# A change to a kernel

A Trainium2 kernel in raw Bass. Each change is traced through the code before it is run; then its result is given, and at the end why.

## The inputs

From the reference program:

~~~python
D_MODEL = 2048
BATCH = 1
SEQ = 256
DEPTH = 2
MIX_WIDTH = 2048
CONV_WIDTH = 1024
CONV_KERNEL = 31
MOBA_HEADS = 8
MOBA_HEAD_DIM = 128
MOBA_WIDTH = MOBA_HEADS * MOBA_HEAD_DIM
MOBA_BLOCK = 256
MOBA_TOPK = 3
MOBA_QCHUNK = 32
EVEN_IN = 3 * CONV_WIDTH + 4 * MOBA_WIDTH
DSA_HEADS = 16
DSA_HEAD_DIM = 128
DSA_WIDTH = DSA_HEADS * DSA_HEAD_DIM
Q_LORA = 512
KV_LORA = 256
IDX_HEADS = 16
IDX_DIM = 64
DSA_TOPK_MAX = 256
DSA_QCHUNK = 128
ODD_IN = Q_LORA + KV_LORA + IDX_DIM + IDX_HEADS + DSA_WIDTH
N_EVEN = (DEPTH + 1) // 2
N_ODD = DEPTH // 2
EPS = 1e-6
DEPTH_2 = 1
CHUNK = 64
GDN_HEAD_DIM = 128
GDN_WIDTH = D_MODEL // 2
GDN_HEADS = GDN_WIDTH // GDN_HEAD_DIM
SC_WIDTH = D_MODEL - GDN_WIDTH
GDN_CONV = 4
SC_CONV = 3
FFN_CONV = 3
N_MEM = 256
XATTN_HEADS = 4
XATTN_HEAD_DIM = D_MODEL // XATTN_HEADS
D_FF = ((8 * D_MODEL // 3 + 255) // 256) * 256
N_MIX_IN = 4 * GDN_WIDTH + 2 * GDN_HEADS + 3 * SC_WIDTH
_drawn_inputs = setup_inputs
def setup_inputs(seed=0):
    out = dict(first_inputs(seed))
    for name, value in second_inputs(seed + 1).items():
        if name != "x":
            out[name + "_2"] = value
    return out
def setup_inputs(seed=0):
    import zlib
    import numpy as np
    out = dict(_drawn_inputs(seed))
    spreads = {}
    factors = {'even_norm': 7.387,
     'even_b_glu': 8.0,
     'even_b_dw': 5.939,
     'even_conv_ln_g': 8.0,
     'even_conv_ln_b': 8.0,
     'even_b_pw': 6.928,
     'odd_norm': 4.069,
     'odd_q_norm': 5.566,
     'odd_kv_norm': 8.0,
     'odd_ik_ln_g': 5.506,
     'odd_ik_ln_b': 6.53,
     'mix_norm_2': 3.703,
     'gdn_out_norm_2': 34.821,
     'xattn_norm_2': 8.0,
     'mem_norm_2': 8.0,
     'ffn_norm_2': 21.149,
     'final_norm_2': 7.853}
    for name, (base, spread) in spreads.items():
        noise = np.random.default_rng([zlib.crc32(name.encode()), seed]).standard_normal(out[name].shape)
        drawn = base * np.exp(spread * noise) if base else spread * noise
        out[name] = jnp.asarray(drawn.astype(out[name].dtype))
    for name, factor in factors.items():
        out[name] = (out[name] * factor).astype(out[name].dtype)
    return out
~~~

## The kernel

This version passes the check below. Parts that the changes do not touch are left out, as marked.

~~~python
from contextlib import ExitStack, contextmanager
import numpy as np
import concourse.bass as bass
from concourse import mybir
F32 = mybir.dt.float32
F32R = mybir.dt.float32r
ACT = mybir.ActivationFunctionType
ALU = mybir.AluOpType
AX_X = mybir.AxisListType.X
P = 128
T = 256
TT = T // P
# ... lines 13 to 16 left out
CW = 1024
CT = CW // P
TAPS = 31
# ... lines 20 to 28 left out
CHUNK = 64
# ... lines 30 to 43 left out
ACC = 2
STG = 4
PAD = 4
class Seg:
    def __init__(self, name, units, kt, staged=False, wide=False):
        self.name, self.units, self.kt, self.staged, self.wide = name, units, kt, staged, wide
        self.paired = staged or name in ("e_k", "e_q", "o_iq", "o_q", "g_c", "x_q", "x_k")
# ... lines 51 to 53 left out
def segments():
    s = [Seg("e_gt", 8, 16), Seg("e_val", 8, 16, True), Seg("e_k", 8, 16),
         Seg("e_q", 8, 16), Seg("e_v", 8, 16, wide=True), Seg("e_bgate", 8, 16),
# ... lines 57 to 67 left out
    for g in s:
        g.n0, g.s0, g.c0, g.d0, g.f0, g.w0 = n, st, c, paired, f, w
# ... lines 70 to 77 left out
class Chain:
    def __init__(self, eng, sem):
        self.eng, self.sem, self.n, self.reg = eng, sem, 0, None
# ... lines 81 to 87 left out
    def loop(self, first, end, step):
        n0 = self.n
        with self.eng.Fori(first, end) as i:
            self.reg = (i - first) * step if step else None
# ... lines 92 to 94 left out
        self.n = n0 + step * (end - first)
def param_rows(a):
    def row(x):
        return x.rearrange("a (m p) -> (a m) p", p=P)
    tables = [[("even_norm", row(a["even_norm"])), ("b_glu", row(a["even_b_glu"])), ("b_dw", row(a["even_b_dw"])),
# ... lines 100 to 108 left out
    dw = a["even_w_dw"].rearrange("a j (m p) -> (a j m) p", p=P)
    tables += [[("dw", dw[0:P])], [("dw_rest", dw[P:TAPS * CT])]]
# ... lines 111 to 120 left out
class Steps:
    def __init__(self):
        self.count, self.place, self.order = {}, {}, []
        add = self.add
# ... lines 125 to 135 left out
        both, first, second = (0, 1), (0,), (1,)
        for t in range(TT):
            for eng, name, halves in (("pe", "gram", both), ("dve", "a_t", both), ("pe", "a_turn", both),
                                      ("dve", "attn", first), ("dve", "low", first), ("dve", "attn", second),
                                      ("dve", "low", second), ("pe", "pow2", both), ("dve", "aoff", both),
                                      ("act", "pow2_c", both), ("pe", "kv_turn", first), ("pe", "pow4", both),
                                      ("dve", "kv_scale", first), ("act", "pow4_c", both), ("dve", "inv2", both),
# ... lines 143 to 169 left out
        self.place[name, key] = (eng, self.count[eng])
        self.order.append((eng, name, key))
    def of(self, eng, first=0):
        return [(name, key) for e, name, key in self.order if e == eng][first:]
def build(nc, a, out):
    S = segments()
    order = list(S.values())
    loads, COL, TABLES = param_rows(a)
    base = (nc.sbuf_base + 31) // 32 * 32
    at = [0]
    def place(name, shape, dt=F32, off=None):
        size = int(np.prod(shape[1:])) * (2 if dt == mybir.dt.bfloat16 else 4)
        if off is None:
            off, at[0] = at[0], (at[0] + size + 31) // 32 * 32
        assert base + off + size <= nc.sbuf_usable_end, (name, base + off + size - nc.sbuf_usable_end)
        return nc.alloc_sbuf_tensor_at(name, shape, dt, offset=base + off)
    KB = 1024
    ring = [place(f"ring{i}", [P, KT, 2 * P]) for i in range(RING)]
    w_hi = place("w_hi", [P, WHL, KT, P], F32R)
    w_lo = place("w_lo", [P, WHL, KT, P], F32R)
    whi, wlo = [w_hi[:, i] for i in range(WHL)], [w_lo[:, i] for i in range(WHL)]
    def flat(ap):
        return ap.rearrange("p a t -> p (a t)")
    def chunk(slot, g):
        n = g.per_chunk * P
        return flat(ring[slot])[:, 0:g.kt * n].rearrange("p (k n) -> p k n", n=n)
    def quarter(w, g, k):
        return flat(w)[:, k * WIDE:(k + 1) * WIDE]
    x = place("x", [P, TT, D])
    H_OFF = at[0]
    h_cat = place("h_cat", [P, KT, 2, T], F32R)
    h_hi, h_lo = h_cat[:, :, 0, :], h_cat[:, :, 1, :]
    stage = place("stage", [P, STG, PAD + T])
    prm = place("prm", [P, TABLES * P])
    ident = place("ident", [P, P])
    ones = place("ones", [P, P])
    causal = place("causal", [P, TT, T])
    eps = place("eps", [P, 1])
    rstd = place("rstd", [P, T])
    part = place("part", [P, 2, TT, 4])
    root = place("root", [P, 2, TT])
    tok_rstd = place("tok_rstd", [P, TT])
    tok_rstd1 = place("tok_rstd1", [P, TT])
    XSQ = at[0]
    dump = place("dump", [P, 2, WIDE], mybir.dt.bfloat16, off=XSQ)
    xsq = place("xsq", [P, T])
    psq = place("psq", [P, T])
    SCR = at[0]
    at[0] += 8 * KB + 256
    AR = at[0]
    xs = place("xs", [P, 2, TT, WIDE], off=SCR)
    rows = place("rows", [P, TABLES, P], off=AR + 8 * KB)
    sig = place("sig", [P, CT, T], off=AR)
    conv = place("conv", [P, CT, T], off=AR)
    ya = place("ya", [P, CT, T], off=AR)
    qe = place("qe", [P, HEADS, T], off=AR + 8 * KB)
    ke = place("ke", [P, HEADS, T], off=AR + 16 * KB)
    ag = place("ag", [P, CT, T], off=AR + 16 * KB)
    ve = place("ve", [P, TT, HEADS * P], off=AR + 24 * KB)
    u = place("u", [P, CT, TAPS - 1 + T], off=AR + 32 * KB)
    bg = place("bg", [P, HEADS, T], off=AR + 32 * KB)
    csq = place("csq", [P, CT, T], off=SCR)
    pe_p = place("pe_p", [P, 2, TT, T], off=SCR)
    pe_pt = place("pe_pt", [P, 2, TT, T], off=SCR + 4 * KB)
    p_third = place("p_third", [P, TT, T], off=XSQ)
    small = place("small", [P, 3, 8], off=SCR + 8 * KB)
    gate = place("gate", [P, DSA_HEADS, T], off=AR)
    qo = place("qo", [P, DSA_HEADS, T], off=AR + 16 * KB)
    ckv = place("ckv", [P, CKT, T], off=AR + 32 * KB)
    cq = place("cq", [P, QT, T], off=AR + 36 * KB)
    dbias = place("dbias", [P, TT, T], off=AR + 36 * KB)
    ik = place("ik", [P, T], off=AR + 40 * KB)
    iw = psq
    ikt = xsq
    osq = place("osq", [P, 6, T], off=SCR)
    orq = place("orq", [P, 2, T], off=SCR + 6 * KB)
    gain1 = place("gain1", [P, D], off=AR + 16 * KB)
    iwt = place("iwt", [P, TT, IDX_HEADS], off=SCR + 8 * KB + 64)
    cq_cat = place("cq_cat", [P, QT, 2, T], F32R, off=AR + 16 * KB)
    cq_hi, cq_lo = cq_cat[:, :, 0, :], cq_cat[:, :, 1, :]
    iq = place("iq", [P, 8, T], off=AR + 24 * KB)
    relu = place("relu", [P, 2, TT, T], off=SCR)
# ... lines 252 to 261 left out
    ysc = place("ysc", [P, CT, T], off=AR + 32 * KB)
# ... lines 263 to 268 left out
    for i, (name, k) in enumerate((("abt", TT * 16), ("beta", TT * GH), ("lg", TT * GH), ("at", TT * GH), ("sp", TT * GH),
# ... lines 270 to 279 left out
        tiles = {}
        for i, name in enumerate(tile_names):
            off = W_OFF + (hh * 16 + i) * 2 * KB if i < 16 else H_OFF + (hh * 4 + i - 16) * 2 * KB
            tiles[name] = place(f"g{hh}_{name}", [P, 4, P], off=off)
        tiles.update({k: tiles[v] for k, v in alias.items()})
        gt.append(tiles)
    state = place("state", [P, GH, P], off=H_OFF + 24 * KB)
    st_tmp = place("st_tmp", [P, GH, P], off=H_OFF + 28 * KB)
    l2 = place("l2", [P, 2, T], off=XSQ)
    o_tok = place("o_tok", [P, GH, P], off=XSQ)
    o_std = place("o_std", [P, 2, GH], off=SCR + 7488)
    memin = place("memin", [P, TT, D], off=AR)
    xv = place("xv", [P, TT, D], off=AR)
    xk = place("xk", [P, KT, T], off=AR + 16 * KB)
    xq = place("xq", [P, 2 * XT, T], off=AR + 32 * KB)
    act_cat = place("act_cat", [P, KT, 2, T], F32R, off=AR)
    act_hi, act_lo = act_cat[:, :, 0, :], act_cat[:, :, 1, :]
    cvg = place("cvg", [P, 2, T], off=AR + 32 * KB)
    cvu = place("cvu", [P, 2, T], off=AR + 34 * KB)
    fsg = place("fsg", [P, 2, T], off=AR + 36 * KB)
    fpr = place("fpr", [P, 2, T], off=AR + 38 * KB)
    gain_out = place("gain_out", [P, D], off=H_OFF)
    BODY0 = [0]
    for _, tiles in FFN_PARTS:
        BODY0.append(BODY0[-1] + tiles // 2)
    def p_slot(a_):
        return (a_ - A_ODD) % 3 if A_ODD <= a_ < A_X else a_ % 2
    def p_tile(a_):
        return p_third[:] if p_slot(a_) == 2 else pe_p[:, p_slot(a_)]
    ps = [nc.alloc_psum_tensor(f"ps{i}", [P, 512], F32) for i in range(8)]
    acc = ps[0:ACC]
    names = ["params_loaded", "tables_loaded", "tables_turned", "x_loaded0", "x_loaded1", "consts_ready", "rows_turned", "params_ready",
# ... lines 312 to 318 stand in the diff
             "idx_ready", "relu_ready", "idx_added", "top_ready", "ql_ready", "ql_drained", "vd_ready", "vd_drained",
             "qkv_silu", "masks_ready", "state_zero", "gdn_pe", "gdn_act", "gdn_dve", "gdn_loaded",
             "mem_loaded", "mem_scaled", "ffn_silu", "ffn_prod", "act_ready",
             "act_chain", "dve_chain", "pool_chain"]
    sem = {n: nc.alloc_semaphore(n) for n in names}
    uk_loaded = [nc.alloc_semaphore(f"uk_loaded{i}") for i in range(UKS)]
    uv_loaded = [nc.alloc_semaphore(f"uv_loaded{i}") for i in range(UVS)]
    loaded = [nc.alloc_semaphore(f"ring_loaded{i}") for i in range(RING)]
    extra = {S["o_small"].c0 + 3: 2, S["g_ab"].c0: 1}
    seg_of_chunk = {g.c0 + j: (g, j) for g in order for j in range(g.chunks)}
    total_chunks = order[-1].c0 + order[-1].chunks
    loads_to, ends = {}, {}
    for c in range(total_chunks):
        g, j = seg_of_chunk[c]
        loads_to[c] = loads_to.get(c - RING, 0) + 1 + extra.get(c, 0)
        ends[c] = g.n0 + min(g.per_chunk * (j + 1), g.units)
    seg_of_unit = {g.n0 + j: (g, j) for g in order for j in range(g.units)}
    seg_of_narrow = {g.f0 + j: (g, j) for g in order if not g.wide for j in range(g.units)}
    H_GROUPS = {"conv": 0, "qe": 2, "ya": 4, "cq": 6, "cq_again": 7, "gate": 8, "gdn": 12, "xattn": 16}
    SQUARES = {0: 8, 1: 16, 2: 32, 4: 40, 3: 48, 5: 56, 6: 64}
    def width(g, j):
        if isinstance(j, int):
            if g.name == "o_small" and j == 7:
                return IDX_HEADS
            if g.name == "g_ab":
                return GH
        return P
    def emptied(g, units, add=0):
        return (sem["summed"], g.d0 + units + add) if g.paired else (sem["drained"], g.f0 + units + add)
    def wview(w, g, k0=0):
        return w.rearrange("(k p) n -> p k n", p=P)[:, k0:k0 + g.kt, :]
    def chunk_src(g, c, k):
        cols2 = g.per_chunk * P
        w1, w2 = a["even_w_in"][0], a["w_mix_in_2"][0]
        start = {"e_gt": (w1, CW), "e_val": (w1, 0), "e_q": (w1, 3 * CW), "e_k": (w1, 4 * CW),
# ... lines 354 to 424 left out
                continue
            for b in range(min(2, g.chunks)):
                load(g, 0, b, False)
            if g is order[0]:
                for row in other_tables:
                    load_rows(sp, row, "tables_loaded")
            if g.chunks > 2:
                with sp.Fori(1, g.chunks // 2) as i:
                    for b in range(2):
                        load(g, i, b, True)
        for c in range(4):
            cols = slice(c * WIDE, (c + 1) * WIDE)
            for t, scaler in enumerate(("dve", "act")):
                sp.wait_ge(sem["out_scaled_" + scaler], c + 1)
                sp.dma_start(out[0, t * P:(t + 1) * P, cols], x[:, t, cols]).then_inc(sem["stored"], 16)
        sp.wait_ge(sem["stored"], 8 * 16)
    @block.gpsimd
    def _(pool):
        ch = Chain(pool, sem["pool_chain"])
        pool.memset(ones[:], 1.0)
        pool.memset(eps[:], EPS)
        ch.link(pool.memset(ident[:], 0.0))
        ch.link(pool.affine_select(out=ident[:], in_=ident[:], compare_op=ALU.not_equal, fill=1.0, base=0,
                                   pattern=[[-1, P]], channel_multiplier=1))
        ch.link(pool.memset(causal[:], 0.0))
        pool.affine_select(out=causal[:], in_=causal[:], compare_op=ALU.is_ge, fill=NEG, base=0,
                           pattern=[[P, TT], [-1, T]], channel_multiplier=1).then_inc(sem["consts_ready"], 1)
        def load_uk(h):
            if h >= UKS:
                pool.wait_ge(sem["ql_ready"], h - UKS + 1)
            pool.dma_start(uk[:, h % UKS, :], a["odd_w_uk"][0, h]).then_inc(uk_loaded[h % UKS], 16)
        def load_uv(h):
# ... lines 457 to 462 stand in the diff
        for h in range(UKS):
            load_uk(h)
        for h in range(UVS, UVS + V_AHEAD):
            load_uv(h)
        for s in range(DSA_HEADS - UKS):
            load_uk(s + UKS)
            if s + UVS + V_AHEAD < DSA_HEADS:
                load_uv(s + UVS + V_AHEAD)
        pool.wait_ge(sem["o_drained"], A_ODD + DSA_HEADS)
        pool.dma_start(gain1[:], a["final_norm"].unsqueeze(0).to_broadcast([P, D])).then_inc(sem["gain1_loaded"], 16)
        pool.wait_ge(sem["ht_ready"], 8 * 3)
        def select(m, cols, pattern, base_, mult, fill=0.0, op=ALU.is_ge):
            v = mat[m][:, cols]
            if len(pattern) == 2:
                v = v.rearrange("p (a b) -> p a b", b=pattern[1][1])
            ch.link(pool.affine_select(out=v, in_=v, compare_op=op, fill=fill, base=base_, pattern=pattern,
                                       channel_multiplier=mult))
        first, second, both = slice(0, CHUNK), slice(CHUNK, P), slice(0, P)
        for name, value in (("triu", 1.0), ("neg_u", 0.0), ("strict_u", 1.0), ("block_sum", 1.0), ("half0", 1.0),
                            ("half1", 1.0), ("neg_bd", -1.0)):
            ch.link(pool.memset(mat[name][:], value))
        for name, base_, fill in (("triu", 0, 0.0), ("neg_u", 0, NEG), ("strict_u", -1, 0.0)):
            select(name, both, [[1, P]], base_, -1, fill)
            select(name, second, [[0, CHUNK]], -CHUNK, 1, fill)
        select("block_sum", first, [[0, CHUNK]], CHUNK - 1, -1)
        select("block_sum", second, [[0, CHUNK]], -CHUNK, 1)
        select("half0", both, [[0, P]], CHUNK - 1, -1)
        select("half1", both, [[0, P]], -CHUNK, 1)
        select("neg_bd", both, [[-16, 8], [0, 16]], 0, 1)
        select("neg_bd", both, [[16, 8], [0, 16]], 15, -1)
        pool.dma_start(sm["alog"][:], a["gdn_a_log_2"].to_broadcast([P, GH])).then_inc(sem["gdn_loaded"], 16)
        pool.dma_start(sm["dtb"][:], a["gdn_dt_bias_2"].to_broadcast([P, GH])).then_inc(sem["gdn_loaded"], 16)
# ... lines 495 to 502 left out
        for p, (_, tiles) in enumerate(FFN_PARTS):
# ... lines 504 to 507 left out
            with ch.loop(0, tiles // 2, 1) as i:
                pool.wait_ge(sem["ffn_silu"], i + BODY0[p] + 1)
                pool.wait_ge(sem["posted"], 4 * i + up.s0 + 4)
# ... lines 511 to 519 left out
        pool.dma_start(gain_out[:], a["final_norm_2"].unsqueeze(0).to_broadcast([P, D])).then_inc(sem["gain_out_loaded"], 16)
# ... lines 521 to 542 left out
    def _(pe):
        mm = nc.tensor.matmul
        def unit(g, j, n, i=None, rhs=None, tiles_ready=None, norm=None, read=None):
# ... lines 546 to 550 left out
            elif g.f0 + j >= ACC:
                before, at = seg_of_narrow[g.f0 + j - ACC]
                pe.wait_ge(*emptied(before, at + 1))
            cat = h_cat if rhs is None else rhs
            o = bank(g, n)
            for step in range(g.kt):
# ... lines 557 to 563 left out
                first, end = step == 0, step == g.kt - 1
                if g.paired:
                    mm(o[:, 0:2 * T], whi[slot][:, k, :], flat(cat[:, k]), start=first, stop=False)
                    ins = mm(o[:, T:2 * T], wlo[slot][:, k, :], cat[:, k, 0, :], start=False, stop=end)
                else:
                    mm(o[:m, 0:T], whi[slot][:, k, 0:m], cat[:, k, 0, :], start=first, stop=False)
# ... lines 570 to 576 left out
        def seg(name, tiles_ready=None, rhs=None, also=None, norm=None, read=None):
            g = S[name]
            straight = g.units % 4 != 0 or g.name == "o_small" or also
            for j in range(g.units if straight else 4):
                unit(g, j, g.n0 + j, None, rhs, tiles_ready if j == 0 else None, norm if j == 0 else None,
                     read if j == g.units - 1 else None)
                if also:
                    also(j)
            if not straight and g.units > 4:
                with pe.Fori(1, g.units // 4) as i:
                    for b in range(4):
                        unit(g, None, g.n0 + b, i, rhs)
        def wide_unit(g, j, cat, tiles_ready, act0, norm=None):
# ... lines 590 to 592 left out
            for t in range(TT):
# ... lines 594 to 596 left out
                for kk in range(g.kq):
# ... lines 598 to 604 left out
                    first, end = step == 0, step == g.kt - 1
                    hi, lo = quarter(whi[slot], g, kk), quarter(wlo[slot], g, kk)
                    mm(o[:], cat[:, k, 0, toks], hi, start=first, stop=False)
# ... lines 608 to 612 left out
        def wide_seg(name, cat=None, tiles_ready=None, act0=None, first=0, norm=None):
            g = S[name]
            for j in range(first, g.units):
# ... lines 616 to 639 left out
        def turn_rows(t, o):
            r = COL["rows", t]
# ... lines 642 to 653 left out
        for name in ("e_val", "e_k", "e_q"):
            seg(name)
        wide_seg("e_v")
        def e_scores(h, o):
            for qt in range(TT):
                ins = mm(o[:, qt * T:(qt + 1) * T], qe[:, h, qt * P:(qt + 1) * P], ke[:, h, :], start=True, stop=True)
            return ins
        def e_values(h, a_):
            o = ps[6 + a_ % 2]
            mm(o[:, 0:T], ve[:, 0, h * P:(h + 1) * P], pe_pt[:, a_ % 2, 0, :], start=True, stop=False)
            return mm(o[:, P:T], ve[:, 1, h * P:(h + 1) * P], pe_pt[:, a_ % 2, 1, P:T], start=False, stop=True)
        def turn_p(a_):
            pe.wait_ge(sem["p_ready"], a_ + 1)
            if a_ >= 2:
                pe.wait_ge(sem["pt_ready"], a_ - 1)
            for kt in range(TT):
                for qt in range(TT):
                    ins = nc.tensor.transpose(ps[4 + a_ % 2][:, kt * T + qt * P:kt * T + qt * P + P],
                                              p_tile(a_)[:, qt, kt * P:(kt + 1) * P], ident[:])
            ins.then_inc(sem["pt_turned"], 1)
        def e_heads_beside(u0):
            def also(j):
                u_ = u0 + j
                if u_ == 1:
                    pe.wait_ge(sem["emptied"], 4)
                if 1 <= u_ <= HEADS:
                    h = u_ - 1
                    if h >= 2:
                        pe.wait_ge(sem["masked"], h - 1)
                    e_scores(h, ps[2 + h % 2]).then_inc(sem["scores_ready"], 1)
                if 3 <= u_ < 3 + HEADS:
                    turn_p(u_ - 3)
                if 4 <= u_ < 4 + HEADS:
                    h = u_ - 4
                    pe.wait_ge(sem["pt_ready"], h + 1)
                    if h >= 2:
# ... lines 690 to 696 stand in the diff
                    ins.then_inc(sem["conv_mean"], 1)
                if u_ == 12:
                    pe.wait_ge(sem["conv_sq"], 1)
                    for c in range(CT):
                        ins = mm(ps[3][:, 0:T], ones[:], csq[:, c, :], start=(c == 0), stop=(c == CT - 1))
                    ins.then_inc(sem["conv_var"], 1)
            return also
        seg("e_bgate", also=e_heads_beside(0))
        seg("e_agate", also=e_heads_beside(8), read="agate_read")
        seg("e_pw", tiles_ready=H_GROUPS["conv"])
        wide_seg("e_out", tiles_ready=H_GROUPS["qe"])
        turn_first(1)
        seg("o_small", norm=1)
        def key_beside(j):
            if j == 0:
                pe.wait_ge(sem["cq_sq"], 1)
                for t in range(QT):
                    mm(ps[2][:, 0:T], ones[:], osq[:, t, :], start=(t == 0), stop=(t == QT - 1))
                for t in range(CKT):
                    mm(ps[3][:, 0:T], ones[:], osq[:, QT + t, :], start=(t == 0), stop=(t == CKT - 1))
                mm(ps[4][:, 0:T], ones[0:IDX_DIM, :], ik[0:IDX_DIM, :], start=True, stop=True).then_inc(sem["cq_stat"], 1)
            if j == 2:
                pe.wait_ge(sem["ik_sq"], 1)
                mm(ps[5][:, 0:T], ones[0:IDX_DIM, :], ikt[0:IDX_DIM, :], start=True, stop=True).then_inc(sem["ik_var"], 1)
            if j == 4:
                for kt in range(TT):
                    ins = nc.tensor.transpose(ps[7][:, T + kt * IDX_HEADS:T + (kt + 1) * IDX_HEADS],
                                              iw[0:IDX_HEADS, kt * P:(kt + 1) * P], ident[0:IDX_HEADS, 0:IDX_HEADS])
                ins.then_inc(sem["iw_turned"], 1)
        def index_beside(j):
            if j == 0:
                pe.wait_ge(*emptied(S["o_iq"], 8))
                pe.wait_ge(sem["iw_ready"], 1)
# ... lines 730 to 800 left out
        A, B, C = (lambda hh: ps[2 + hh]), (lambda hh: ps[4 + hh]), (lambda hh: ps[6 + hh])
# ... lines 802 to 833 left out
        def log_rows(t, hh):
# ... lines 835 to 837 left out
            one = lambda name: lambda i: sm[name][:, t * GH + 4 * hh + i:t * GH + 4 * hh + i + 1].to_broadcast([P, P])
# ... lines 839 to 883 left out
        def kv_turn(t, hh):
# ... lines 885 to 888 left out
            else:
                pe.wait_ge(sem["posted"], S["g_b"].s0 + 8)
# ... lines 891 to 934 left out
        def gdn_beside(s0):
            def also(j):
                s = s0 + j
# ... lines 938 to 954 left out
        wide_seg("g_out", tiles_ready=H_GROUPS["gdn"], first=1, norm=4)
# ... lines 956 to 1013 left out
        wide_seg("x_out", tiles_ready=H_GROUPS["xattn"], first=2)
# ... lines 1015 to 1019 left out
    def _(act):
        af = nc.scalar.activation
        act.dma_start(x[:, 1, :], a["x"][0, P:2 * P]).then_inc(sem["x_loaded1"], 16)
        for row in first_table:
            load_rows(act, row, "params_loaded")
        st = {"split": 0, "drained": 0, "squared": 0}
        def split(g, j, n, i=None):
            slot, m, kn = n % WHL, width(g, j), (n if i is None else n + 4 * i)
            c = g.c0 + (n - g.n0) // g.per_chunk
            act.wait_ge(loaded[c % RING], 16 * loads_to[c] + (0 if i is None else 16 * i))
            if i is not None or n >= WHL:
                act.wait_ge(sem["acc_ready"], kn - WHL + 1)
            if g.wide:
                size = g.kq * WIDE
                u0 = ((n - g.n0) % 2) * size
                af(flat(whi[slot])[:, 0:size], flat(ring[c % RING])[:, u0:u0 + size], ACT.Copy).then_inc(sem["hi_ready"], 1)
                return
            u0 = ((n - g.n0) % g.per_chunk) * P
            af(whi[slot][:, 0:g.kt, 0:m], chunk(c % RING, g)[:, :, u0:u0 + m], ACT.Copy).then_inc(sem["hi_ready"], 1)
        def drain(g, n, i=None):
            if g.wide:
                return
            j, kn = n - g.n0, n if i is None else n + 4 * i
            act.wait_ge(sem["acc_ready"], kn + 1)
            jj = j if i is None else j + 4 * i
            src = bank(g, n)[:, T:2 * T] if g.paired else bank(g, n)[:, 0:T]
            at_j = bass.ds(jj, 1)
            if g.staged:
                s, ks = g.s0 + j, g.s0 + j + (0 if i is None else 4 * i)
                act.wait_ge(sem["posted"], ks - STG + 1)
                ins = af(stage[:, s % STG, PAD:PAD + T], src, ACT.Copy)
            elif g.name == "e_gt":
                ins = af(sig[:, at_j, :].rearrange("p a t -> p (a t)"), src, ACT.Sigmoid, bias=col("b_glu", CT + jj))
# ... lines 1053 to 1059 stand in the diff
            elif g.name == "o_small":
                if j < QT:
                    ins = af(cq[:, j, :], src, ACT.Copy)
                elif j < QT + CKT:
                    ins = af(ckv[:, j - QT, :], src, ACT.Copy)
                elif j == 6:
                    ins = af(ik[:], src, ACT.Copy)
                else:
                    ins = af(iw[0:IDX_HEADS, :], src[0:IDX_HEADS], ACT.Copy, scale=(IDX_HEADS * IDX_DIM) ** -0.5)
            elif g.name in ("o_gate0", "o_gate1"):
                ins = af(gate[:, bass.ds(jj + 8 * int(g.name[-1]), 1), :].rearrange("p a t -> p (a t)"), src, ACT.Silu)
            elif g.name == "g_z":
                ins = af(gz[:, at_j, :].rearrange("p a t -> p (a t)"), src, ACT.Silu)
            elif g.name == "x_q":
                if j >= 2 * XT:
                    act.wait_ge(sem["scores_ready"], A_X + j // XT - 1)
                ins = af(xq[:, j % (2 * XT):j % (2 * XT) + 1, :].rearrange("p a t -> p (a t)"), src, ACT.Copy)
            elif g.name == "x_k":
                ins = af(xk[:, at_j, :].rearrange("p a t -> p (a t)"), src, ACT.Copy)
            elif g.name == "g_c":
                ins = af(ysc[:, at_j, :].rearrange("p a t -> p (a t)"), src, ACT.Copy)
            elif g.name == "g_ab":
                ins = af(ab[j][0:GH, :], src[0:GH], ACT.Copy)
            elif g.name in ("o_iq", "o_q"):
                ins = af({"o_iq": iq, "o_q": qo}[g.name][:, at_j, :].rearrange("p a t -> p (a t)"), src, ACT.Copy)
            else:
                raise ValueError(g.name)
            ins.then_inc(sem["drained"], 1)
        def col(name, j=0):
            return prm[:, bass.ds(j + COL[name], 1)]
        def split_to(n1):
            for n in range(st["split"], n1):
                g, j = seg_of_unit[n]
# ... lines 1093 to 1098 left out
        def late_silu(i):
            act.wait_ge(sem["posted"], S["g_qkv"].s0 + 4 * i + 4)
            v = qkv[:, bass.ds(4 * i, 4), :].rearrange("p a t -> p (a t)")
            af(v, v, ACT.Silu).then_inc(sem["qkv_silu"], 1)
        def seg(name, late=None, unrolled=False):
            g = S[name]
            straight = g.units % 4 != 0 or g.name == "o_small" or unrolled or g.per_chunk > 2
            for j in range(g.units if straight else 4):
                split_to(g.n0 + j + 1)
                drain_to(g.n0 + j + 1 - LAG)
                if late:
                    late(0, j)
            if not straight and g.units > 4:
                with act.Fori(1, g.units // 4) as i:
                    for b in range(4):
                        split(g, None, g.n0 + b, i)
                        drain(g, g.n0 + b - LAG, i)
                        if late:
                            late(i, b)
                st["split"], st["drained"] = g.n0 + g.units, g.n0 + g.units - LAG
# ... lines 1119 to 1168 left out
        def norm(k, source, roots, free):
# ... lines 1170 to 1172 left out
            for c in range(5):
                if c < 4:
                    scaled(k, source, c)
                if c >= 1:
                    if k == 0 and c == 1:
                        act.wait_ge(sem["params_ready"], 1)
# ... lines 1179 to 1198 left out
        for name in ("e_gt", "e_val", "e_k", "e_q"):
# ... lines 1200 to 1214 left out
        def e_heads_beside(u0):
            def also(i, b):
# ... lines 1217 to 1222 left out
                if u_ == 14:
                    act.wait_ge(sem["conv_centred"], 1)
                    act.wait_ge(sem["o_ready"], HEADS)
                    af(csq[:], conv[:], ACT.Square).then_inc(sem["conv_sq"], 1)
                if u_ == 15:
                    act.wait_ge(sem["conv_var"], 1)
                    af(rstd[:], ps[3][:, 0:T], ACT.Sqrt, bias=eps[:], scale=1.0 / CW).then_inc(sem["conv_std"], 1)
            return also
        seg("e_bgate", e_heads_beside(0), unrolled=True)
        seg("e_agate", e_heads_beside(8), unrolled=True)
# ... lines 1233 to 1235 left out
        act.wait_ge(sem["conv_normed"], 1)
        for c in range(CT):
            af(conv[:, c, :], conv[:, c, :], ACT.Silu, bias=col("cln_b", c), scale=col("cln_g", c)).then_inc(sem["conv_silu"], 1)
        drain_to(agate.n0 + 7)
        def conv_round(q):
            act.wait_ge(sem["agate_read"], q + 1)
            h_round(H_GROUPS["conv"] + q, 1, lambda _: conv[:, 4 * q:4 * q + 4],
                    lambda _: act.wait_ge(sem["conv_silu"], 4 * q + 4), 4 * q)
        def qe_round(q):
# ... lines 1245 to 1247 left out
            h_round(H_GROUPS["qe"] + q, 1, lambda _: qe[:, 4 * q:4 * q + 4], lambda _: None, CT + 4 * q)
        def ya_round(q):
            if q == 0:
                act.wait_ge(sem["acc_ready"], pw.n0 + 8)
            h_round(H_GROUPS["ya"] + q, 1, lambda _: ya[:, 4 * q:4 * q + 4],
                    lambda _: act.wait_ge(sem["posted"], pw.s0 + 4 * q + 4), 4 * q)
# ... lines 1254 to 1348 left out
        A, B, C = (lambda hh: ps[2 + hh]), (lambda hh: ps[4 + hh]), (lambda hh: ps[6 + hh])
        def ab_exp():
# ... lines 1351 to 1353 left out
            ach.link(af(sm["sp"][:], sm["at"][:], ACT.Abs))
# ... lines 1355 to 1414 left out
        def gdn_beside(s0):
            def also(i, b):
                s = s0 + 4 * i + b
# ... lines 1418 to 1432 left out
        def ysc_round(q):
            af(h_hi[:, CT + 4 * q:CT + 4 * q + 4], ysc[:, 4 * q:4 * q + 4], ACT.Copy).then_inc(sem["hhi_ready"], 1)
# ... lines 1435 to 1519 left out
        for p in range(3):
            bodies = FFN_PARTS[p][1] // 2
            def gate_silu(i):
                act.wait_ge(sem["posted"], 4 * i + S[f"f_up{p}"].s0 + 2)
# ... lines 1524 to 1550 left out
    def _(dve):
        ch = Chain(dve, sem["dve_chain"])
        tt, stt = nc.vector.tensor_tensor, nc.vector.scalar_tensor_tensor
        st = {"split": 0, "posted": 0}
        def col(name, j=0):
            return prm[:, bass.ds(j + COL[name], 1)]
# ... lines 1557 to 1571 left out
        def conv_post(src, dst, jj, taps, n_taps, stride):
            return conv_to(src, flat(dst[:, bass.ds(jj, 1), :]), n_taps,
                           lambda tap: prm[:, bass.ds(jj + COL[taps] + tap * stride, 1)])
        def conv_to(src, o, n_taps, weight):
            for tap in range(n_taps):
                win = src[:, PAD - n_taps + 1 + tap:PAD - n_taps + 1 + tap + T]
                w = weight(tap)
                if tap == 0:
                    ins = nc.vector.tensor_scalar(o, win, w, None, ALU.mult)
                else:
                    ch.link(ins)
                    ins = stt(o, win, w, o, ALU.mult, ALU.add)
            return ins
        def post(g, n, i=None):
# ... lines 1586 to 1591 left out
            whole = {"e_k": ke, "e_q": qe, "o_iq": iq, "o_q": qo, "g_c": ysc, "x_q": xq, "x_k": xk}.get(g.name)
            s = g.s0 + j
# ... lines 1594 to 1598 left out
            if g.name == "e_val":
                ins = stt(flat(u[:, at_j, TAPS - 1:]), z, col("b_glu", jj), flat(sig[:, at_j, :]), ALU.add, ALU.mult)
            elif g.name == "g_qkv":
                ins = conv_post(z_pad(s), qkv, jj, "gdn_conv", 4, 3 * GH)
            elif g.name.startswith("f_up"):
# ... lines 1604 to 1610 left out
                ins = conv_to(z_pad(s), dst, 3, lambda tap: prm[:, bass.ds(2 * ib + COL[f"ffn_conv{tap}"] + t0, 1)])
            elif g.name == "g_h":
                dve.wait_ge(sem["posted"], g.s0 + jj)
                ch.link(tt(chp[:, PAD:], z, flat(ysc[:, at_j, :]), ALU.mult))
                ins = conv_post(chp, ysc, jj, "sc_conv", 3, CT)
# ... lines 1616 to 1621 left out
            ins.then_inc(sem["posted"], 1)
# ... lines 1623 to 1627 left out
        def post_to(n1):
            for n in range(st["posted"], n1):
                post(seg_of_unit[n][0], n)
            st["posted"] = max(st["posted"], n1)
        def seg(name, also=None, links=0, unrolled=False):
            g = S[name]
            straight = g.units % 4 != 0 or g.name == "o_small" or unrolled or g.per_chunk > 2
            for j in range(g.units if straight else 4):
                split_to(g.n0 + j + 1)
                post_to(g.n0 + j + 1 - LAG)
                if also:
                    also(j // 4, j % 4)
            if not straight and g.units > 4:
                with ch.loop(1, g.units // 4, links) as i:
                    for b in range(4):
                        split(g, None, g.n0 + b, i)
                        post(g, g.n0 + b - LAG, i)
                        if also:
                            also(i, b)
                st["split"], st["posted"] = g.n0 + g.units, g.n0 + g.units - LAG
# ... lines 1648 to 1697 left out
                lo(k, b)
        def norm(k, source, roots):
            total(SQUARES[k]).then_inc(sem["totalled"], 1)
            inverse(roots, tok_rstd).then_inc(sem["rstd_ready"], 1)
            dve.wait_ge(sem["rstd_ready"], roots)
            turned_rows(k, source)
        def h_rest(group0, q, source, tile0=0):
            dve.wait_ge(sem["hhi_ready"], group0 + q + 1)
            t = slice(tile0 + 4 * q, tile0 + 4 * q + 4)
            tt(h_lo[:, t], source, h_hi[:, t].bitcast(F32),
               ALU.subtract).then_inc(sem["h_ready"], 1)
        dve.sem_inc(sem["posted"], STG)
        nc.vector.memset(stage[:], 0.0)
        def copy_params(tables):
            for t in tables:
                r = COL["rows", t]
                ins = nc.vector.tensor_copy(prm[:, t * P:t * P + r], ps[PRM_BANK + t // 4][:, (t % 4) * P:(t % 4) * P + r])
            ins.then_inc(sem["params_ready"], 1)
        def tables_beside(i, b):
            if 4 * i + b == 4:
                dve.wait_ge(sem["tables_turned"], 1)
                copy_params(range(1, TABLES))
                dve.wait_ge(sem["params_ready"], 2)
                ch.link(nc.vector.memset(u[:, :, 0:TAPS - 1], 0.0))
        dve.sem_inc(sem["totalled"], 1)
        dve.wait_ge(sem["rows_turned"], 1)
        copy_params(range(1))
        inverse(1, tok_rstd).then_inc(sem["rstd_ready"], 1)
        dve.wait_ge(sem["rstd_ready"], 1)
        dve.wait_ge(sem["params_ready"], 1)
        turned_rows(0, x)
        seg("e_gt", tables_beside, unrolled=True)
# ... lines 1730 to 1737 stand in the diff
                    if tap == 0:
                        dve.wait_ge(sem["posted"], S["e_val"].s0 + c + 1)
                        ins = nc.vector.tensor_scalar(o, win, w, col("b_dw", c), ALU.mult, ALU.add)
                    else:
                        dve.wait_ge(sem["conv_tap"], n - 1)
# ... lines 1743 to 1752 stand in the diff
            post_to(g.n0 + j + 1 - LAG)
            e_v_taps(j // 4, j % 4)
        def mask_step(a_, bias, scale, bank_=None):
            dve.wait_ge(sem["scores_ready"], a_ + 1)
            if a_ >= 2:
                dve.wait_ge(sem["pt_turned"], a_ - 2 if A_ODD <= a_ < A_X else a_ - 1)
            src = (ps[2 + a_ % 2] if bank_ is None else bank_)[:]
            if bias is None:
                ins = nc.vector.tensor_scalar(flat(p_tile(a_)), src, scale, None, ALU.mult)
            else:
                ins = stt(flat(p_tile(a_)), src, scale, flat(bias[:]), ALU.mult, ALU.add)
            ins.then_inc(sem["masked"], 1)
            dve.wait_ge(sem["masked"], a_ + 1)
            nc.vector.tensor_reduce(small[:, p_slot(a_), 0:2], p_tile(a_), AX_X, ALU.max, negate=True)\
              .then_inc(sem["max_ready"], 1)
        def scale_step(a_):
            dve.wait_ge(sem["exp_done"], a_ + 1)
            k = p_slot(a_)
            ch.link(nc.vector.reciprocal(small[:, k, 4:6], small[:, k, 2:4]))
# ... lines 1772 to 1778 stand in the diff
                    taps(0, b)
                if 4 <= u_ < 4 + HEADS:
                    mask_step(u_ - 4, causal, MOBA_SCALE)
                if 5 <= u_ < 5 + HEADS:
                    scale_step(u_ - 5)
                if 7 <= u_ < 7 + HEADS:
                    h = u_ - 7
                    dve.wait_ge(sem["o_ready"], h + 1)
                    dve.wait_ge(*emptied(S["e_bgate"], h + 1))
                    tt(qe[:, h, :], ps[6 + h % 2][:, 0:T], bg[:, h, :], ALU.mult).then_inc(sem["o_drained"], 1)
                if u_ == 14:
                    dve.wait_ge(sem["conv_mean"], 1)
                    ch.link(nc.vector.tensor_scalar(psq[:], ps[2][:, 0:T], 1.0 / CW, None, ALU.mult))
                    mean = psq[:].unsqueeze(1).to_broadcast([P, CT, T])
                    tt(conv[:], conv[:], mean, ALU.subtract).then_inc(sem["conv_centred"], 1)
                if u_ == 15:
                    dve.wait_ge(sem["conv_std"], 1)
                    ch.link(nc.vector.reciprocal(rstd[:], rstd[:]))
                    dve.wait_ge(sem["conv_centred"], 1)
                    tt(conv[:], conv[:], rstd[:].unsqueeze(1).to_broadcast([P, CT, T]), ALU.mult)\
                        .then_inc(sem["conv_normed"], 1)
            return also
        seg("e_bgate", e_heads_beside(0), unrolled=True)
        seg("e_agate", e_heads_beside(8), unrolled=True)
        pw, e_out = S["e_pw"], S["e_out"]
        split_to(pw.n0 + 2)
        h_rest(H_GROUPS["conv"], 0, conv[:, 0:4])
        split_to(pw.n0 + 3)
        h_rest(H_GROUPS["conv"], 1, conv[:, 4:8])
        section("e_pw")
        seg("e_pw", lambda i, b: h_rest(H_GROUPS["qe"], 4 * i + b - 1, qe[:, 16 * i + 4 * b - 4:16 * i + 4 * b], CT)
            if 4 * i + b in (1, 2) else None)
# ... lines 1811 to 1862 left out
        seg("o_gate0", key_beside, unrolled=True)
        seg("o_iq")
        seg("o_gate1", index_beside, unrolled=True)
# ... lines 1866 to 1879 left out
        seg("o_q", top_k, unrolled=True)
# ... lines 1881 to 1915 left out
        A, B, C = (lambda hh: ps[2 + hh]), (lambda hh: ps[4 + hh]), (lambda hh: ps[6 + hh])
        t3 = lambda name, n=TT: sm[name][:].rearrange("p (t h) -> p t h", t=n)
        all4 = lambda m: m[:].unsqueeze(1).to_broadcast([P, 4, P])
        b4 = lambda bank_: bank_[:].rearrange("p (h c) -> p h c", h=4)
        def ab_copy():
# ... lines 1921 to 1923 left out
            return tt(t3("at"), t3("abt")[:, :, GH:2 * GH], sm["dtb"][:].unsqueeze(1).to_broadcast([P, TT, GH]), ALU.add)
        def log_decay():
            after(dve, "ab_exp")
            ch.link(stt(sm["lg"][:], sm["at"][:], 0.0, sm["sp"][:], ALU.max, ALU.add))
            return stt(t3("lg"), t3("lg"), -1.0, sm["alog"][:].unsqueeze(1).to_broadcast([P, TT, GH]), ALU.mult, ALU.mult)
# ... lines 1929 to 1989 left out
        def kv_scale(t, hh):
            after(dve, "kv_turn", t, hh)
            g_ = gt[hh]
            f = lambda name: sm[name][:, t * GH + 4 * hh:t * GH + 4 * hh + 4].unsqueeze(2).to_broadcast([P, 4, P])
# ... lines 1994 to 2001 left out
        def v_new(t, j, hh):
# ... lines 2003 to 2010 left out
            e = sm["tot"][:, (2 * t + j) * GH + 4 * hh:(2 * t + j) * GH + 4 * hh + 4].unsqueeze(2).to_broadcast([P, 4, P])
# ... lines 2012 to 2021 left out
        def o_scale(t):
# ... lines 2023 to 2025 left out
            return tt(o_tok[:], o_tok[:], r.unsqueeze(2).to_broadcast([P, GH, P]), ALU.mult)
# ... lines 2027 to 2038 left out
        def gdn_beside(s0):
            def also(i, b):
                s = s0 + 4 * i + b
# ... lines 2042 to 2053 left out
        seg("g_z", gdn_beside(0), unrolled=True)
        seg("g_c", gdn_beside(8), unrolled=True)
        dve.wait_ge(sem["posted"], S["g_qkv"].s0 + 24)
        dve.wait_ge(sem["ht_ready"], 8 * 3)
        ch.link(nc.vector.memset(chp[:], 0.0))
        seg("g_h", gdn_beside(16), unrolled=True)
        seg("g_b", gdn_beside(24), unrolled=True)
# ... lines 2061 to 2064 left out
        def ysc_rest(q):
            dve.wait_ge(sem["hhi_ready"], H_GROUPS["gdn"] + q + 1)
            k = slice(CT + 4 * q, CT + 4 * q + 4)
# ... lines 2068 to 2193 left out
~~~

## The check

Each version is built for the chip and then run in the instruction-level simulator with its race detector on. The run must end, and the outputs must be finite and agree with the reference within bounds. A version can fail by a data race, a semaphore race, a deadlock, NaN or inf, wrong values, a read of memory that it has not written, or a refusal by the build. The simulator fills memory that was never written with NaN and refuses most reads of bytes that still belong to an earlier tile.

## Change 1, to the kernel above

~~~diff
--- before.py
+++ after.py
@@ -312,7 +312,7 @@
              "hi_ready", "lo_ready", "acc_ready", "drained", "summed", "posted",
              "row_ready", "emptied", "squared", "gained", "totalled", "std_ready", "rstd_ready", "scaled_dve", "scaled_act", "turned",
              "ht_hi", "ht_ready", "tiles_read", "agate_read", "hhi_ready", "h_ready", "x_normed", "gain1_loaded", "gain_out_loaded",
-             "conv_tap", "conv_mean", "conv_centred", "conv_sq", "conv_var", "conv_std", "conv_normed", "conv_silu",
+             "conv_tap", "pool_tap", "conv_mean", "conv_centred", "conv_sq", "conv_var", "conv_std", "conv_normed", "conv_silu",
              "scores_ready", "masked", "max_ready", "exp_done", "p_ready", "pt_turned", "pt_ready",
              "o_ready", "o_drained", "out_scaled_dve", "out_scaled_act", "stored",
              "cq_sq", "cq_stat", "cq_std", "cq_normed", "ik_sq", "ik_var", "ik_std", "ckv_normed", "iw_turned", "iw_ready",
@@ -457,6 +457,18 @@
             if h >= UVS:
                 pool.wait_ge(sem["vd_ready"], h - UVS + 1)
             pool.dma_start(uv[:, h % UVS], a["odd_w_uv"][0, h].rearrange("(c p) d -> p c d", p=P)).then_inc(uv_loaded[h % UVS], 16)
+        pool.wait_ge(sem["params_ready"], 2)
+        for n in range(2 * TAPS):
+            c, tap = n % 2, n // 2
+            o, win = conv[:, c, :], u[:, c, tap:tap + T]
+            w = prm[:, c + COL["dw"] + tap * CT:c + COL["dw"] + tap * CT + 1]
+            if tap == 0:
+                pool.wait_ge(sem["posted"], S["e_val"].s0 + c + 1)
+                ins = pool.tensor_scalar(o, win, w, prm[:, c + COL["b_dw"]:c + COL["b_dw"] + 1], ALU.mult, ALU.add)
+            else:
+                pool.wait_ge(sem["pool_tap"], n - 1)
+                ins = pool.scalar_tensor_tensor(o, win, w, o, ALU.mult, ALU.add)
+            ins.then_inc(sem["pool_tap"], 1)
         pool.wait_ge(sem["acc_ready"], S["o_gate1"].n0 + 8)
         for h in range(UVS):
             load_uv(h)
@@ -690,7 +702,8 @@
                         pe.wait_ge(sem["o_drained"], h - 1)
                     e_values(h, h).then_inc(sem["o_ready"], 1)
                 if u_ == 11:
-                    pe.wait_ge(sem["conv_tap"], TAPS * CT)
+                    pe.wait_ge(sem["conv_tap"], TAPS * (CT - 2))
+                    pe.wait_ge(sem["pool_tap"], 2 * TAPS)
                     pe.wait_ge(sem["masked"], HEADS)
                     for c in range(CT):
                         ins = mm(ps[2][:, 0:T], ones[:], conv[:, c, :], start=(c == 0), stop=(c == CT - 1))
@@ -1053,7 +1066,9 @@
             elif g.name in ("e_k", "e_q"):
                 ins = af({"e_k": ke, "e_q": qe}[g.name][:, at_j, :].rearrange("p a t -> p (a t)"), src, ACT.Copy)
             elif g.name == "e_bgate":
-                act.wait_ge(sem["conv_tap"], 2 * TAPS * (j // 2 + 1))
+                act.wait_ge(sem["pool_tap"], 2 * TAPS)
+                if j >= 2:
+                    act.wait_ge(sem["conv_tap"], 2 * TAPS * (j // 2))
                 ins = af(bg[:, at_j, :].rearrange("p a t -> p (a t)"), src, ACT.Silu)
             elif g.name == "e_agate":
                 ins = af(ag[:, at_j, :].rearrange("p a t -> p (a t)"), src, ACT.Silu)
@@ -1730,8 +1745,8 @@
         def conv_taps(first, per_unit, from_unit=0):
             def also(i, b):
                 at = 4 * i + b - from_unit
-                for n in range(first + at * per_unit, min(first + (at + 1) * per_unit, CT * TAPS)) if at >= 0 else ():
-                    two, tap = n // (2 * TAPS), n % (2 * TAPS) // 2
+                for n in range(first + at * per_unit, min(first + (at + 1) * per_unit, (CT - 2) * TAPS)) if at >= 0 else ():
+                    two, tap = n // (2 * TAPS) + 1, n % (2 * TAPS) // 2
                     c = 2 * two + n % 2
                     o, win = conv[:, c, :], u[:, c, tap:tap + T]
                     w = prm[:, c + COL["dw"] + tap * CT:c + COL["dw"] + tap * CT + 1]
@@ -1743,10 +1758,10 @@
                         ins = stt(o, win, w, o, ALU.mult, ALU.add)
                     ins.then_inc(sem["conv_tap"], 1)
             return also
-        seg("e_val", conv_taps(0, 7, 4), unrolled=True)
-        seg("e_k", conv_taps(28, 7), unrolled=True)
-        seg("e_q", conv_taps(84, 7), unrolled=True)
-        e_v_taps = conv_taps(140, 8)
+        seg("e_val", conv_taps(0, 6, 6), unrolled=True)
+        seg("e_k", conv_taps(12, 6), unrolled=True)
+        seg("e_q", conv_taps(60, 6), unrolled=True)
+        e_v_taps = conv_taps(108, 7)
         g = S["e_v"]
         for j in range(g.units):
             split_to(g.n0 + j + 1)
@@ -1772,7 +1787,7 @@
             tt(p_tile(a_), p_tile(a_), small[:, k, 4:6].unsqueeze(2).to_broadcast([P, TT, T]),
                ALU.mult).then_inc(sem["p_ready"], 1)
         def e_heads_beside(u0):
-            taps = conv_taps(204, 11)
+            taps = conv_taps(164, 6)
             def also(i, b):
                 u_ = u0 + 4 * i + b
                 if u_ < 4:
~~~

### Trace

1. The diff, hunk by hunk.
   - Names list: adds the semaphore `pool_tap`.
   - Pool block: 62 instructions compute `conv[:, 0]` and `conv[:, 1]` from `u` and `prm`. They wait on `params_ready`, `posted` and `pool_tap`, and increment `pool_tap`.
   - PE at `u_ == 11`: the `conv_tap` target falls from 31*8 to 31*6, and a wait `pool_tap >= 62` is added.
   - ACT `e_bgate` drain: waits for all Pool taps, then for `2 * TAPS * (j // 2)` DVE taps when `j >= 2`.
   - DVE `conv_taps`: limit 186, `two` shifted by one.
   - Schedule: starts 0, 12, 60, 108, 164; rates 6, 6, 6, 7, 6; first offset 6 units.

2. DVE numbering. `two = n // 62 + 1`, `tap = n % 62 // 2`, `c = 2 * two + n % 2`.
   - n=0 and 1 give c=2 and 3, tap 0.
   - n=61 gives c=3, tap 30; n=62 gives c=4, tap 0.
   - n=185 gives two=3, tap=30, c=7.
   Channels 2 to 7 each get 31 taps, and Pool has 0 and 1. No channel is dropped or doubled.

3. Does the schedule join without a gap?
   - `e_val` has 8 units; from unit 6, two units of 6 give n=0..11. `e_k` starts at 12.
   - `e_k` takes 48 and ends at 60; `e_q` takes 48 and ends at 108.
   - `e_v`, 8 units of 7, adds 56 and ends at 164. The old 140 + 8*8 = 204 confirms 8 units.
   - Beside `e_bgate`, u_=0..3 cover 164..169, 170..175, 176..181 and 182..185, capped by 186.
   The total is 186, exactly what PE awaits.

4. Could DVE wait on a post it has not yet issued? At `e_val` j=6, `post_to(g.n0 + j + 1 - LAG)` runs before `also`. Tap 0 of c=2,3 needs units 0..3 posted, so 7-LAG >= 4. The old code at j=4 needed units 0 and 1, so 5-LAG >= 2. Both give LAG <= 3, so the margin is identical whatever LAG is. c=4,5 begin at n=62 and c=6,7 at n=124, both long after `e_val`'s posts. No self-wait appears.

5. Pool operands: who writes them first?
   - `prm` is filled by two `copy_params` calls, each incrementing `params_ready`; Pool waits for 2.
   - `u[:, c, TAPS - 1:]` is written by the `e_val` post, which increments `posted`; Pool waits for `s0 + c + 1` at tap 0 of each channel.
   - The left padding comes from `ch.link(nc.vector.memset(u[:, :, 0:TAPS - 1], 0.0))`. It is issued during `e_gt` at j=4, before any `e_val` post. The printed `Chain` omits the body of `link`, but the code uses it everywhere to order dependent operations.
   - `sem_inc(sem["posted"], STG)` might make `posted` run ahead. However, `act.wait_ge(sem["posted"], ks - STG + 1)` frees a stage slot after the unit STG earlier, so `s0` carries that offset. DVE's own tap 0 and `late_silu` use the same form.
   The first reads are covered.

6. Pool's destination. `conv` and `sig` share `AR` with equal shapes, so `conv[:, c]` overwrites exactly `sig[:, c]`. The last reader of `sig[:, c]` is the `e_val` post of unit c, which increments `posted`. Tap 0 waits for that count, and later taps follow in queue order. `rows` starts at AR+8 KiB, beyond `conv`. DVE writes only channels 2 to 7 of `conv` meanwhile, so the bytes are disjoint.

7. Does Pool's read-after-write close? Instruction n reads what n-2 wrote.
   - n=2: waits `pool_tap >= 1`, so n=0 has completed.
   - n=32: waits 31, so 0..30 are complete.
   - n=61: waits 60, so 0..59 are complete.
   The Trainium skill's GPSIMD page warns that consecutive Pool instructions are no barrier between cores. Here the producer's semaphore is awaited, and each core serves the same 16 partitions throughout. Only Pool increments `pool_tap`, in queue order.

8. Does `bg` overwrite unread `u`? Both begin at AR+32 KiB. A `u` channel has 286*4 = 1144 bytes; a `bg` head has 1024.
   - j=0: 0..1023 touches c=0. j=1: 1024..2047 touches c=0,1. Channel 2 begins at 2288, so no DVE wait is needed; all Pool taps are awaited.
   - j=2: 2048..3071 touches c=1,2; j=3: 3072..4095 touches c=2,3. The wait is 62, covering c=2,3.
   - j=4: 4096..5119 touches c=3,4; j=5 touches c=4,5. The wait is 124, covering through c=5.
   - j=6 touches c=5,6 and j=7 (7168..8191) touches c=6,7, which begins at 8008. The wait is 186.
   Every overlap is covered; `unrolled=True` keeps `j` the unit's own number.

9. Deadlock? Besides its own `pool_tap`, Pool's new block waits only on `params_ready` and `e_val` posts, both ahead of `e_bgate`. The preceding Pool work is constants. Its later `acc_ready` wait is for `o_gate1`, downstream of `e_bgate`, and stands after the taps. ACT's last DVE requirement, 186 at j=6, is issued by u_=3, where the old 248 was also met. For j=2 and 4 the requirements 62 and 124 are already below 164. No cycle forms.

10. Readers of the finished `conv`. PE waits 186 and 62 before its mean matmuls. DVE's in-place subtraction waits on `conv_mean`, which follows those matmuls, and so follows both producers. `csq` waits on `conv_centred`. The order carries through.

11. Are the new operands legal? All are SBUF float32; Pool touches no PSUM. The two pointer scalars in `tensor_scalar` share a dtype, and all operands start at partition 0. The skill lists `tensor_tensor` and other operations for GPSIMD; about `scalar_tensor_tensor` with a pointer scalar there the Trainium skill does not say. This is the remaining doubt. Port sharing with DVE costs time only.

12. Weighing: the riskiest access is ACT's `bg` write over `u`, closed by `pool_tap >= 62` and the shifted `conv_tap` counts. Tap coverage, first reads and ordering all close. The residue is a possible build refusal of the Pool operation, or an unseen wait on the old `conv_tap` count, which no printed buffer needs. The forecast is a pass.

Verdict before the run: it passes the check (chance of passing: 78 in 100).

### Result

The version was refused by the build.

~~~text
ValueError: I-862: Engine Pool is invalid for TensorScalarPtr instruction. Must be DVE. A scalar_tensor_tensor runs only on the Vector engine (DVE), and the compiler refuses the program. Use nc.vector.scalar_tensor_tensor
  line 2206, in kernel: build(nc, args, out)
  line 441, in build: @block.gpsimd
  line 470, in _: ins = pool.scalar_tensor_tensor(o, win, w, o, ALU.mult, ALU.add)
~~~

## Trying a fix

The message names Pool, the instruction TensorScalarPtr and line 470, `ins = pool.scalar_tensor_tensor(o, win, w, o, ALU.mult, ALU.add)`, and says that this operation runs only on DVE. The change's Pool loop reaches it first at n=2, tap 1. The `pool.tensor_scalar` calls of n=0 and 1 come earlier and were not refused. Step 11 left this operation as a doubt only. To keep the channels on Pool, the repair has to multiply and add in two Pool instructions, so it needs scratch for the product and a wait or an explicit drain between them. `psq` serves: DVE's printed write to it follows `conv_mean`, behind PE's `pool_tap >= 62`. Using one buffer for both channels means that product n must wait for add n-1, hence a `pool_tap` target of n. No other printed Pool line uses the operation.

~~~diff
--- before.py
+++ after.py
@@ -467,6 +467,7 @@
                 ins = pool.tensor_scalar(o, win, w, prm[:, c + COL["b_dw"]:c + COL["b_dw"] + 1], ALU.mult, ALU.add)
             else:
-                pool.wait_ge(sem["pool_tap"], n - 1)
-                ins = pool.scalar_tensor_tensor(o, win, w, o, ALU.mult, ALU.add)
+                pool.wait_ge(sem["pool_tap"], n)
+                ch.link(pool.tensor_scalar(psq[:], win, w, None, ALU.mult))
+                ins = pool.tensor_tensor(o, psq[:], o, ALU.add)
             ins.then_inc(sem["pool_tap"], 1)
         pool.wait_ge(sem["acc_ready"], S["o_gate1"].n0 + 8)
~~~

The refused operation is gone, and `pool_tap` still ends at 62, since only tap 0 and the adds increment it. `ch.link` likely orders each product before its add, and the wait for n protects both `psq` and `conv`. The risks are an unprinted use of `psq`, or of `dump` over its bytes, between `e_val` and `e_bgate`, and a second refusal of a Pool operation. Printed users of `psq` come later, so a pass is likely. Chance of passing: 82 in 100.

The patched version passed the check.

The run confirms that Pool takes this split: `tensor_scalar` with one pointer scalar, then `tensor_tensor`; the patched version was not run on a chip. The patch cures the fault and keeps the channels on Pool. It gives up the overlap of the two channels' taps. A second buffer in `xsq` could keep `n - 1`, untested. That `psq` was free earlier and that `ch.link` orders the pair rested on left-out lines.

## Why change 1 failed

An operation has to be one that its issuing engine accepts, whatever waits surround it. For the fused multiply-add the rule comes from the build's message; the Trainium skill's GPSIMD page supports `tensor_tensor` on Pool. Before the change every tap was issued by DVE, those after tap 0 as `stt`, which is `nc.vector.scalar_tensor_tensor`, so the form was legal.

On a chip. The build refuses this version, so no program exists and nothing reaches a chip.

The trace in hindsight. Step 11 went wrong in its weighing. It looked at the right instruction, found no positive support for it on Pool, and still left its legality as a doubt only. Step 12 then called ACT's `bg` write the riskiest access, kept the refusal as a residue and forecast a pass at 78, which was wrong. The printed kernel offered a warning, though no proof: every printed use of the fused form before the change goes through `stt` on DVE, and the printed Pool compute was only `memset` and `affine_select`.

The deciding steps on order, 3, 4 and 8, hold. The patched version keeps their final counts, 186 and 62, and the check found no race in them.

To carry over. When a change moves a Vector instruction to Pool, check that exact instruction, with its pointer scalar, for support on Pool before tracing its semaphores. For `scalar_tensor_tensor` the builder accepts only DVE.
